# A change to a kernel

A Trainium2 kernel in raw Bass. Each change is traced through the code before it is run; then its result is given, and at the end why.

## The inputs

From the reference program:

~~~python
D_MODEL = 1024
BATCH = 1
SEQ = 512
DEPTH = 2
NORM_EPS = 1e-6
N_BUCKETS = 32
MAX_DISTANCE = 128
N_ATTN_HEADS = 8
SSM_HEADS = 8
SSM_HEAD_DIM = 64
SSM_D_INNER = SSM_HEADS * SSM_HEAD_DIM
SSM_GROUPS = 2
SSM_STATE = 128
SSM_CONV = 4
SSM_CHUNK = 128
SSM_CONV_CH = SSM_D_INNER + 2 * SSM_GROUPS * SSM_STATE
DSA_HEADS = N_ATTN_HEADS
DSA_HEAD_DIM = 64
IDX_HEADS = 4
IDX_DIM = 64
DSA_TOPK = 256
DSA_Q_BLOCK = 128
EVEN_SPLITS = (SSM_D_INNER, SSM_CONV_CH, SSM_HEADS, DSA_HEADS * DSA_HEAD_DIM, DSA_HEAD_DIM, DSA_HEAD_DIM, IDX_HEADS * IDX_DIM, IDX_DIM, IDX_HEADS)
EVEN_COLS = sum(EVEN_SPLITS)
EVEN_MIX = SSM_D_INNER + DSA_HEADS * DSA_HEAD_DIM
NSA_HEADS = N_ATTN_HEADS
NSA_KV_GROUPS = 2
NSA_HEAD_DIM = 128
NSA_KV_DIM = NSA_KV_GROUPS * NSA_HEAD_DIM
CMP_BLOCK = 32
CMP_STRIDE = 16
SEL_BLOCK = 64
SEL_TOPN = 16
WINDOW = 512
NSA_Q_BLOCK = 32
ODD_SPLITS = (NSA_HEADS * NSA_HEAD_DIM,) + (NSA_KV_DIM,) * 6 + (3 * NSA_HEADS,)
ODD_COLS = sum(ODD_SPLITS)
~~~

The reference program's inputs, by name, type and shape:

~~~text
x: float32 [1, 512, 1024]
rel_bias: float32 [32, 8]
attn_norm: float32 [2, 1024]
ffn_norm: float32 [2, 1024]
even_w_in: float32 [1, 1024, 2508]
even_conv_w: float32 [1, 4, 1024]
even_conv_b: float32 [1, 1024]
even_dt_bias: float32 [1, 8]
even_a_log: float32 [1, 8]
even_d_skip: float32 [1, 8]
even_ssm_norm: float32 [1, 512]
even_q_norm: float32 [1, 64]
even_k_norm: float32 [1, 64]
even_w_out: float32 [1, 1024, 1024]
odd_w_in: float32 [1, 1024, 2584]
odd_q_norm: float32 [1, 128]
odd_kc_norm: float32 [1, 128]
odd_ks_norm: float32 [1, 128]
odd_kw_norm: float32 [1, 128]
odd_cmp_pos_k: float32 [1, 32, 128]
odd_cmp_pos_v: float32 [1, 32, 128]
odd_cmp_k_w1: float32 [1, 4096, 128]
odd_cmp_k_w2: float32 [1, 128, 128]
odd_cmp_v_w1: float32 [1, 4096, 128]
odd_cmp_v_w2: float32 [1, 128, 128]
odd_w_out: float32 [1, 1024, 1024]
moe_router_group: float32 [2, 1024, 4]
moe_router_expert: float32 [2, 4, 1024, 8]
moe_w_gate: float32 [2, 32, 1024, 512]
moe_w_up: float32 [2, 32, 1024, 512]
moe_w_down: float32 [2, 32, 512, 1024]
~~~

## The kernel

This version passes the check below. Parts that the changes do not touch are left out, as marked.

~~~python
from contextlib import ExitStack, contextmanager
import numpy as np
import concourse.bass as bass
from concourse import mybir
F32 = mybir.dt.float32
BF16 = mybir.dt.bfloat16
I32 = mybir.dt.int32
ALU = mybir.AluOpType
ACT = mybir.ActivationFunctionType
AX = mybir.AxisListType
P = 128
SEQ, DM = 512, 1024
NT = SEQ // P
KD = DM // P
# ... lines 15 to 48 left out
NE = MG * EPG
FF = 512
NA = 2 * SEQ
CAP = 64
NX = (NA - 1) // (CAP + 1)
# ... lines 54 to 56 left out
FH = FF // 2
EW = 2 * KD * FF + (FF // P) * DM
RING = 3
# ... lines 60 to 62 left out
O_X = RING * EW
O_HT = O_X + NT * DM
O_ROWS = O_HT + KD * SEQ
# ... lines 66 to 76 left out
def wait_apart(eng, *waits):
    waits = [(sem, value if isinstance(value, int) else eng.to_reg(value)) for sem, value in waits]
    if not isinstance(waits[0][1], int):
        eng.wait_ge(waits[0][0], 1)
    for sem, value in waits:
        eng.wait_ge(sem, value)
class Chain:
    def __init__(self, eng, sem):
        self.eng, self.sem, self.n, self.term = eng, sem, 0, None
    def __call__(self, ins):
        self.n += 1
        ins.then_inc(self.sem, 1)
# ... lines 89 to 92 left out
    def loose(self, ins):
        self.n += 1
        ins.then_inc(self.sem, 1)
    def enter(self, i, per_trip):
        self.term, self.start, self.per = i * per_trip, self.n, per_trip
# ... lines 98 to 114 left out
def past(name):
    return COUNTS_ON[name][1] if name in COUNTS_ON else 0
# ... lines 117 to 126 left out
def bcast_rows(ap, n, parts=P):
    return bass.AP(ap.tensor, ap.offset, [[0, parts], [1, n]])
def split(ap, *dims):
    names = "abcd"[:len(dims)]
    return ap.rearrange(f"p ({' '.join(names)}) -> p {' '.join(names)}", **dict(zip(names, dims)))
def build(nc, ins, out):
    ctx = ExitStack()
    with ctx:
        ctx.enter_context(nc.allow_non_contiguous_dma(reason="small parameters, channels onto partitions"))
        env = Env(nc, ctx)
        sb, S = env.sb, env.s
        dram = lambda name, shape: nc.dram_tensor(name, shape, F32, kind="Internal").ap()
        arena = sb("arena", [P, ARENA])
        bank = [ctx.enter_context(nc.psum_tensor(f"bank{n}", [P, 512], F32)) for n in range(8)]
        def at(off, *dims):
            n = int(np.prod(dims))
            return split(arena[:, off:off + n], *dims) if len(dims) > 1 else arena[:, off:off + n]
# ... lines 144 to 151 left out
        score_base = sb("score_base", [P, SEQ])
# ... lines 153 to 158 left out
        gain = sb("gain", [P, DM])
# ... lines 160 to 162 left out
        hT = at(O_HT, KD, SEQ)
        rows = at(O_ROWS, NT, DM)
        NORM = {"n0": 0, "m0n": 1, "n2": 2, "m1n": 3}
        TURN = {"n0": 0, "eo": 1, "m0n": 2, "n2": 3, "oo": 4, "m1n": 5}
        def rows_ready(eng, tag, tiles):
            eng.wait_ge(S("norm_row"), NT * NORM[tag] + tiles)
# ... lines 169 to 173 left out
        def norm_pool(pool, tag):
            for i in range(NT):
# ... lines 176 to 178 left out
                nc.gpsimd.tensor_scalar(s_, s_, 1.0 / DM, EPS, ALU.mult, ALU.add).then_inc(S("norm_ms"), 1)
                pool.wait_ge(S("norm_ms"), n)
                nc.gpsimd.tensor_tensor(rstd[:, i:i + 1], s_, nhalf[:, 0:1], ALU.pow).then_inc(S("norm_rstd"), 1)
        def norm_row(dve, tag, i):
            dve.wait_ge(S("norm_rstd"), NT * NORM[tag] + i + 1)
            dve.wait_ge(S("gain_in"), 16 * (NORM[tag] + 1))
            nc.vector.scalar_tensor_tensor(rows[:, i, :], xt[:, i, :], rstd[:, i:i + 1], gain[:], ALU.mult,
                                           ALU.mult).then_inc(S("norm_row"), 1)
        def norm_turns(dve, tag):
            for i in range(NT):
                turn_evac(dve, tag, hT, i, 1)
# ... lines 190 to 205 left out
        def turn_evac(eng, tag, dst, i, half):
            eng.wait_ge(S("turned"), 2 * NT * TURN[tag] + 2 * i + half + 1)
            d = dst[:, 4 * half:4 * half + 4, i * P:(i + 1) * P]
            b = split(bank[(2 * i + half) % 4][:, :], 4, P)
            ins_ = nc.vector.tensor_copy(d, b) if half else nc.scalar.activation(d, b, ACT.Copy)
            ins_.then_inc(S(f"turn_out{half}"), 1)
# ... lines 212 to 218 left out
        class Attention:
# ... lines 220 to 237 left out
            def macros_ago(self, it, m, k):
                return self.sem("o"), self.m0 + it * M + m - k + 1 + O_FIRST
# ... lines 240 to 280 left out
            def act(self, act):
                if self.first:
                    act.sem_inc(self.sem("pt"), 2)
                with self.loop(act) as (it, v):
                    for t in range(self.U + 2):
                        if t >= 2:
# ... lines 287 to 292 left out
                            nc.scalar.activation(self.pT[0:w, t % 2, 0:nk, :], split(bank[2 + t % 2][0:w, 0:nk * P], nk, P),
                                                 ACT.Copy).then_inc(self.sem("pt"), 1)
# ... lines 295 to 306 left out
            def dve(self, dve, link):
# ... lines 308 to 310 left out
                with self.loop(dve, link) as (it, v):
                    for t in range(self.U + 5):
                        if t < self.U:
# ... lines 314 to 317 left out
                            first = i == 0 and b == 0
                            wait_apart(dve, (self.sem("qk"), n + 1), (self.sem("tr"), n + 1),
                                       *([(self.sem("biases"), self.staged(it, s))] if first else []))
# ... lines 321 to 327 left out
                        if t >= 5:
                            s, i, b, br = self.units[t - 5]
                            if b == self.NB - 1:
                                m = NT * s + i
                                dve.wait_ge(self.sem("coef"), self.m0 + it * M + m + 1)
                                dve.wait_ge(self.sem("pv"), self.u0 + it * self.U + t - 5 + 3)
                                self.finish(self, dve, link, v, s, m, i).then_inc(self.sem("o"), 1)
            def stage(self, act, it, s):
                wait_apart(act, (self.sem("o"), self.m0 + (it - 1) * M + (s + 1) * NT + O_FIRST))
                nc.scalar.activation(self.queries[s], self.q_of(it, s), ACT.Copy).then_inc(self.sem("queries"), 1)
                nc.scalar.activation(self.biases[s][..., ::-1], self.b_of(it, s), ACT.Copy).then_inc(self.sem("biases"), 1)
# ... lines 339 to 362 left out
        def outproj_dve(dve, tag, next_tag):
            for half in range(2):
                for i in range(NT):
# ... lines 366 to 368 left out
                    nc.vector.tensor_tensor(xs, xs, bank[4 + n % 4][:, :], ALU.add).then_inc(S(f"{tag}_add"), 1)
# ... lines 370 to 439 left out
        def even_sp(sp):
            for i in range(NT):
                sp.dma_start(xt[:, i, :], ins["x"][0, i * P:(i + 1) * P, :]).then_inc(S("x_in"), 16)
            sp.dma_start(gain[:], bcast_rows(ins["attn_norm"][0, :], DM)).then_inc(S("gain_in"), 16)
            load_chunk(sp, 0, EV_CHUNKS, w_in, ew, "ep", CHUNK_JOBS)
            sp.wait_ge(S("relb_ones"), 1)
            sp.dma_start(relb[0:NB, :], ins["rel_bias"]).then_inc(S("table_in"), 16)
            sp.dma_start(table[0:NB + 1, :], ins["bucket_table"]).then_inc(S("table_in"), 16)
            load_chunk(sp, 1, EV_CHUNKS, w_in, ew, "ep", CHUNK_JOBS)
            sp.dma_start(conv_b[:], ins["even_conv_b"][0].rearrange("(c p) -> p c", p=P)).then_inc(S("par_in"), 16)
            for k in range(TAPS):
                sp.dma_start(conv_w[:, k, :],
                             ins["even_conv_w"][0, k].rearrange("(c p) -> p c", p=P)).then_inc(S("par_in"), 16)
            for t_, name in ((dt_bias, "even_dt_bias"), (a_log, "even_a_log"), (d_skip, "even_d_skip")):
                sp.dma_start(t_[:], bcast_rows(ins[name][0], SH)).then_inc(S("par_in"), 16)
            for n, name in enumerate(("even_q_norm", "even_k_norm")):
                for half in range(2):
                    sp.dma_start(head_gain[half * HD:(half + 1) * HD, n:n + 1],
                                 ins[name][0].rearrange("(p c) -> p c", c=1)).then_inc(S("par_in"), 16)
# ... lines 459 to 465 left out
            sp.dma_start(ssm_gain, bcast_rows(ins["even_ssm_norm"][0], DI)).then_inc(S("ssm_gain_in"), 16)
            sp.wait_ge(S("ep_mm"), J_END)
            sp.dma_start(e_wo[0], ins["even_w_out"][0, :, 0:512].rearrange("(k p) c -> p k c", p=P)).then_inc(S("eo_w0"), 16)
            sp.dma_start(e_wo[1], ins["even_w_out"][0, :, 512:1024].rearrange("(k p) c -> p k c", p=P)).then_inc(S("eo_w1"), 16)
# ... lines 470 to 610 left out
        def even_act(act):
# ... lines 612 to 614 left out
            for half in range(2):
                act.wait_ge(S("bias_mm"), half + 1)
                nc.scalar.activation(brow[0:HEADS, half * 512:(half + 1) * 512], bank[4 + half][0:HEADS, :],
                                     ACT.Copy).then_inc(S("brow"), 1)
# ... lines 619 to 625 left out
            nc.scalar.activation(ikB[HD:P, :], bank[J_IK][HD:P, :], ACT.Copy).then_inc(S("ep_ev"), 1)
            ev(J_IW, iw[:], split(bank[J_IW][:, 0:NT * IH], NT, IH)).then_inc(S("ep_ev"), 1)
            turned(act, "n0")
            for u, (i, h) in enumerate(SC):
# ... lines 630 to 633 left out
                nc.scalar.activation(relu[:, u % 2, 0:L], bank[4 + u % 2][:, 0:L], ACT.Relu,
                                     scale=float(ID * IH) ** -0.5).then_inc(S("ix_relu"), 1)
# ... lines 636 to 668 left out
            for i in range(NT):
                act.wait_ge(S("tok_turned"), 2 * i + 1)
                nc.scalar.activation(xtok[:, i, :], bank[4][:, :], ACT.Copy).then_inc(S("tok_out"), 1)
                act.wait_ge(S("tok_turned"), 2 * i + 2)
                nc.scalar.activation(btok[:, i, :], bank[5][:, 0:SG * SN], ACT.Copy).then_inc(S("tok_out"), 1)
# ... lines 674 to 677 left out
            for i in range(NT):
# ... lines 679 to 685 left out
                nc.scalar.activation(qrows[:, i, :], bank[4 + i % 2][:, :], ACT.Copy).then_inc(S("ep_ev"), 1)
# ... lines 687 to 694 left out
            nc.scalar.activation(kA[0:HD, :], bank[0][0:HD, :], ACT.Copy, scale=head_gain[0:HD, 1:2]).then_inc(S("qk_out"), 1)
            nc.scalar.activation(kB[HD:P, :], bank[0][HD:P, :], ACT.Copy, scale=head_gain[HD:P, 1:2]).then_inc(S("qk_out"), 1)
# ... lines 697 to 708 left out
        def even_pool(pool):
# ... lines 710 to 753 left out
            def head_norm(n, sums):
                pool.wait_ge(S("ssq"), n + 1)
                g_.tensor_scalar(sums, sums, 1.0 / HD, EPS, ALU.mult, ALU.add).then_inc(S("ssq_ms"), 1)
# ... lines 757 to 759 left out
            for i in range(NT):
                pool.wait_ge(S("y_sq"), 2 * i + 2)
                g_.tensor_scalar(ssg[:], ssg[:], 1.0 / (DI // SG), EPS, ALU.mult, ALU.add).then_inc(S("y_ms"), 1)
# ... lines 763 to 769 left out
        def even_dve(dve, link):
# ... lines 771 to 775 left out
            for u, (i, h) in enumerate(SC):
# ... lines 777 to 779 left out
                v_.scalar_tensor_tensor(sc, relu[:, u % 2, 0:L], iw[:, i, h:h + 1],
                                        score_base[:, SEQ - L:] if h == 0 else sc, ALU.mult, ALU.add).then_inc(S("ix_acc"), 1)
# ... lines 782 to 803 left out
            def key_sums():
                dve.wait_ge(S("sq"), 1)
                v_.tensor_reduce(ssq[:, :, HEADS:HEADS + 1], kjunk, AX.X, ALU.add).then_inc(S("ssq"), 1)
            def query_sums(i):
                dve.wait_ge(S("sq"), i + 2)
                v_.tensor_reduce(ssq[:, i, 0:HEADS], split(junk[:, i, :], HEADS, HD), AX.X, ALU.add).then_inc(S("ssq"), 1)
# ... lines 810 to 819 left out
            for i in range(NT):
# ... lines 821 to 823 left out
                v_.tensor_tensor(to_end[:], alast[:], acum[:, i, :], ALU.subtract).then_inc(S("alast"), 1)
# ... lines 825 to 842 left out
                for g in range(SG):
                    dve.wait_ge(S("decay"), 2 * i + g + 1)
                    dve.wait_ge(S("cbm"), i + 1)
                    v_.tensor_tensor(seg[:, g], seg[:, g], cbm[:, g:g + 1, :].broadcast_to((P, 4, P)), ALU.mult).then_inc(S("mt"), 1)
# ... lines 847 to 853 left out
                if i < NT - 1:
# ... lines 855 to 857 left out
                    else:
                        link(v_.tensor_tensor(split(state, SH, SD), split(state, SH, SD), heads_bc(cdecay[:], SD), ALU.mult))
                        v_.tensor_tensor(state, state, bank[2][:, :], ALU.add).then_inc(S("state"), 1)
# ... lines 861 to 877 left out
            for q in range(2):
                v_.tensor_tensor(krn[:, :, q * HD:(q + 1) * HD], kvd[:, :, 0:HD],
                                 ssq[:, :, HEADS:HEADS + 1].broadcast_to((P, NT, HD)), ALU.mult).then_inc(S("kn"), 1)
# ... lines 881 to 890 left out
        def loop_pairs(eng, link=None):
# ... lines 892 to 952 left out
        def odd_sp(sp):
            sp.wait_ge(S("m_x"), 2 * NT)
            for n, name in enumerate(("odd_cmp_k_w1", "odd_cmp_v_w1")):
                sp.dma_start(cw1[n], ins[name][0].rearrange("(r d) h -> d r h", d=OD)).then_inc(S(f"cw1_in{n}"), 16)
            for n, name in enumerate(("odd_q_norm", "odd_ks_norm", "odd_kw_norm", "odd_kc_norm")):
                sp.dma_start(qk_gain[:, n:n + 1], ins[name][0].rearrange("(p c) -> p c", c=1)).then_inc(S("opar_in"), 16)
            for n, name in enumerate(("odd_cmp_pos_k", "odd_cmp_pos_v")):
                sp.dma_start(posT[:, n, :], ins[name][0].rearrange("r d -> d r")).then_inc(S("opar_in"), 16)
            for n, name in enumerate(("odd_cmp_k_w2", "odd_cmp_v_w2")):
                sp.dma_start(cw2[:, n, :], ins[name][0]).then_inc(S("opar_in"), 16)
# ... lines 963 to 965 left out
            load_bias(sp, "T_in1")
            sp.wait_ge(S("op_mm"), past("op_mm") + K_Q)
            sp.dma_start(o_wo[1], ins["odd_w_out"][0, :, 512:1024].rearrange("(k p) c -> p k c", p=P)).then_inc(S("oo_w1"), 16)
            sp.wait_ge(S("op_mm"), past("op_mm") + K_END)
# ... lines 970 to 976 stand in the diff
            turn_pe(pe, "n2", lambda i, k: rows[:, i, k * P:(k + 1) * P], lambda e, i: rows_ready(e, "n2", i + 1))
            turned(pe, "n2")
            def job(n, runs):
                if n >= 4:
                    pe.wait_ge(S("op_ev"), past("op_ev") + n - 3)
                for o, lhs, rhs in runs:
                    for k in range(KD):
                        mm = nc.tensor.matmul(o, lhs(k), rhs(k), start=(k == 0), stop=(k == KD - 1))
                mm.then_inc(S("op_mm"), 1)
            def tokens(n, w, i, cols):
                job(n, [(bank[n % 4][:, 0:cols], lambda k: hT[:, k, i * P:(i + 1) * P], lambda k: w[:, k, 0:cols])])
# ... lines 988 to 1047 left out
        def odd_act(act):
# ... lines 1049 to 1051 left out
            def ev(n, dst, src):
                act.wait_ge(S("op_mm"), past("op_mm") + n + 1)
                nc.scalar.activation(dst, src, ACT.Copy).then_inc(S("op_ev"), 1)
# ... lines 1055 to 1078 left out
            nc.scalar.activation(kc_rows, split(bank[4][0:NC, 0:OG * OD], OG, OD), ACT.Copy).then_inc(S("kc_raw"), 1)
            act.wait_ge(S("c_rows"), past("c_rows") + 2)
            nc.scalar.activation(vc, split(bank[5][0:NC, 0:OG * OD], OG, OD), ACT.Copy).then_inc(S("kc_raw"), 1)
            ev_queries(1)
            act.wait_ge(S("kc_turned"), past("kc_turned") + 1)
            nc.scalar.activation(kcT, split(bank[7][:, 0:OG * NC], OG, NC), ACT.Copy, scale=qk_gain[:, 3:4]).then_inc(S("kcT"), 1)
            act.wait_ge(S("qscale"), past("qscale") + 1)
            for half in range(2):
                for i in range(NT):
                    n = NT * half + i
                    act.wait_ge(S("oq_turned"), past("oq_turned") + n + 1)
                    nc.scalar.activation(oqT[:, 4 * half:4 * half + 4, i * P:(i + 1) * P], split(bank[2 + n % 2][:, :], 4, P),
                                         ACT.Copy, scale=qk_gain[:, 0:1]).then_inc(S("oq_out"), 1)
# ... lines 1092 to 1098 left out
        def odd_pool(pool):
# ... lines 1100 to 1103 left out
            def head_rstd(n, done, cols):
                pool.wait_ge(S("oss"), past("oss") + done)
                o = oss[:, :, cols]
                g_.tensor_scalar(o, o, 1.0 / OD, EPS, ALU.mult, ALU.add).then_inc(S("oss_ms"), 1)
# ... lines 1108 to 1112 left out
            g_.tensor_scalar(kc_ss[:], kc_ss[:], 1.0 / OD, EPS, ALU.mult, ALU.add).then_inc(S("kc_ms"), 1)
# ... lines 1114 to 1118 left out
        def odd_dve(dve, link):
# ... lines 1120 to 1133 left out
            for q in range(2):
                for g in range(OG):
                    src = cT[:, q, g, :]
                    win = bass.AP(src.tensor, src.offset, [list(src.ap[0]), [1, CB], [CS, NC]])
                    v_.tensor_tensor(blk[q][:, :, g * NC:(g + 1) * NC], win,
                                     posT[:, q, :].unsqueeze(2).broadcast_to((P, CB, NC)), ALU.add).then_inc(S("blk"), 1)
# ... lines 1140 to 1144 left out
            def query_squares(half):
                for i in range(NT):
# ... lines 1147 to 1149 left out
                    v_.tensor_reduce(oss[:, i, 4 * half:4 * half + 4], split(qjunk, 4, OD), AX.X, ALU.add).then_inc(S("oss"), 1)
# ... lines 1151 to 1163 left out
            v_.tensor_reduce(kc_ss[:].unsqueeze(2), kc_sq, AX.X, ALU.add).then_inc(S("kc_ss"), 1)
            dve.wait_ge(S("kc_rstd"), past("kc_rstd") + 1)
            v_.tensor_tensor(kc_rows, kc_rows, kc_ss[:].unsqueeze(2).broadcast_to((NC, OG, OD)), ALU.mult).then_inc(S("kc_n"), 1)
# ... lines 1167 to 1174 left out
        def loop_heads(eng, link=None):
# ... lines 1176 to 1212 left out
        odd_att = Attention("oa", [[o_compressed(i), o_branch(i, 0), o_branch(i, 1)] for i in range(NT)],
                            loop_heads, HEADS // STAGES,
                            [at(O_CT + n * SEQ, SEQ) for n in range(STAGES)],
# ... lines 1216 to 1218 left out
                            o_work, odd_weigh, odd_finish, before=even_att)
        router_w = [sb(f"router_w{n}", [P, KD, NR]) for n in range(2)]
        dest = sb("dest", [P, 2, NT], I32)
        weight = sb("weight", [P, 2, NT])
# ... lines 1223 to 1236 stand in the diff
        r0 = 2 * EW + 2 * KD * FF
        lgt = at(r0, NT, NR); r0 += NT * NR
        cand = at(r0, NT, EPG); r0 += NT * EPG
        eqs = at(r0, NT, EPG); r0 += NT * EPG
        oh_g = at(r0, NT, MG); r0 += NT * MG
        es = at(r0, NT, EPG); r0 += NT * EPG
        oh_e = at(r0, 2, NT, EPG); r0 += 2 * NT * EPG
        prod = at(r0, 2 * NT, NE); r0 += 2 * NT * NE
        oh = at(r0, 2, NT, NE); r0 += 2 * NT * NE
        oh_sum = split(arena[:, r0:r0 + NT * NE // 2].bitcast(BF16), NT, NE); r0 += NT * NE // 2
        before = at(r0, NT, NE); r0 += NT * NE
        load = at(r0, NE); r0 += NE
        xn = at(r0, NE); r0 += NE
        xend = at(r0, NE); r0 += NE
        xrow = at(r0, NE); r0 += NE
        cmp_ = at(r0, NE, MORE); r0 += NE * MORE
        cmpx = at(r0, NX, NE); r0 += NX * NE
        more_f = at(r0, 1 + NX); r0 += 1 + NX
        small = at(r0, 12, NT); r0 += 12 * NT
        pos = at(r0, 2 * NT); r0 += 2 * NT
        base = at(r0, 2 * NT); r0 += 2 * NT
# ... lines 1258 to 1264 stand in the diff
                sp.dma_start(wgu[u][:, n].rearrange("p (h j) f -> p h (j f)", h=2), src).then_inc(S(f"{t}_wgu{u}"), 16)
        def down_weights(sp, t, layer, e, u):
            src = ins["moe_w_down"][layer, bass.ds(e, 1)].rearrange("e (h p j) d -> p (e h) (j d)", h=2, j=2)
            sp.dma_start(wd[u].rearrange("p (h j) d -> p h (j d)", h=2), src).then_inc(S(f"{t}_wd{u}"), 16)
        def weights(sp, t, layer, e, u):
# ... lines 1270 to 1285 stand in the diff
        def turn_rows():
            for j in range(4):
                mm = nc.tensor.transpose(bank[0][:, j * P:(j + 1) * P], xe[:, j::4], ident[:])
            return mm
        def copy_x():
            return nc.scalar.activation(xeT, split(bank[0][:, :], 4, P), ACT.Copy)
        def gate_up_mms(u):
            for n in range(KD):
                half, j = n // 4, n % 4
                for fh in range(2):
                    mm = nc.tensor.matmul(bank[1][fh * CAP:(fh + 1) * CAP, :], xeT[:, j, half * CAP:(half + 1) * CAP],
                                          wgu[u][:, :, n, fh * FH:(fh + 1) * FH], start=(n == 0), stop=(n == KD - 1))
            return mm
        def turn_hidden():
            for j in range(2):
                mm = nc.tensor.transpose(bank[2][:, j * P:(j + 1) * P], hid[:, j::2], ident[:])
            return mm
        def down_mms(u):
            for n in range(FF // P):
                fh, j = n // 2, n % 2
                for dh in range(2):
                    mm = nc.tensor.matmul(bank[3][dh * CAP:(dh + 1) * CAP, :], hidT[:, j, fh * CAP:(fh + 1) * CAP],
                                          wd[u][:, n, dh * 512:(dh + 1) * 512], start=(n == 0), stop=(n == FF // P - 1))
            return mm
        def store_y(act, t, layer, u, blk_n):
# ... lines 1311 to 1316 stand in the diff
            eng.wait_ge(S(f"{x}_step"), j * X_STEPS + 1 + step)
        def ones_for(dve, t, c, link):
            wait_apart(dve, (S(f"{t}_picked"), c + 1))
            pick_ones(link).then_inc(S(f"{t}_ones"), 1)
        def picked(pe, t, c):
            pe.wait_ge(S(f"{t}_ones"), c + 1)
            pe.wait_ge(S(f"{t}_rows"), c + 1)
            pick_rows().then_inc(S(f"{t}_picked"), 1)
        def rows_out(act, t, c):
            act.wait_ge(S(f"{t}_picked"), c + 2)
# ... lines 1327 to 1348 left out
        def silu(act, t, c):
            act.wait_ge(S(f"{t}_gu"), c + 1)
            act.wait_ge(S(f"{t}_hid"), c + 1)
            nc.scalar.activation(act_g, bank[1][:, 0:FH], ACT.Silu).then_inc(S(f"{t}_g"), 1)
        def y_out(act, t, layer, c, cu, u, blk_n):
            act.wait_ge(S(f"{t}_dn"), c + 2)
            act.wait_ge(S(f"{t}_yout{u}"), 16 * (cu + 1))
            nc.scalar.activation(yb[:, u, :], bank[3][:, :], ACT.Copy).then_inc(S(f"{t}_y"), 1)
            act.wait_ge(S(f"{t}_y"), c + 2)
            store_y(act, t, layer, u, blk_n)
        def hidden(dve, t, c):
            dve.wait_ge(S(f"{t}_g"), c + 1)
            dve.wait_ge(S(f"{t}_hturn"), c + 1)
            nc.vector.tensor_tensor(hid, act_g, bank[1][:, FH:2 * FH], ALU.mult).then_inc(S(f"{t}_hid"), 1)
        def hid_out(dve, t, c):
            dve.wait_ge(S(f"{t}_hturn"), c + 2)
            nc.vector.tensor_copy(hidT, split(bank[2][:, 0:2 * P], 2, P)).then_inc(S(f"{t}_hT"), 1)
# ... lines 1366 to 1372 stand in the diff
                    link.leave(TRIPS)
            for u in range(NE - RING * TRIPS):
                e = RING * TRIPS + u
                body(e, e + L * NE, TRIPS + L * uses(u), u, NE - 1 - e)
        def uses(u):
            return TRIPS + (1 if u < NE - RING * TRIPS else 0)
        def fence(eng, t, L):
            for u in range(RING):
                eng.wait_ge(S(f"{t}_yout{u}"), 32 * uses(u) * (L + 1) + 16)
        def further(eng, t, layer, body, first=None, last=None, none=None):
            eng.wait_ge(S("m_routed"), past("m_routed") + layer + 1)
            n = eng.value_load(more_i[0:1, 0:1], min_val=0, max_val=NX)
            with eng.If(n > 0):
                fence(eng, t, layer)
                if first:
                    first()
                if body:
                    with eng.Fori(0, NX) as j:
                        with eng.If(n > j):
                            body(j)
                        with eng.Else():
                            eng.nop()
                        eng.nop()
                if last:
                    last(n)
            with eng.Else():
                if none:
                    none()
                else:
                    eng.nop()
            eng.nop()
        def moe_sp(sp, L, mixed, prev_norm, att):
            t, x = "m", f"mx{L}"
            rows_ready(sp, prev_norm, NT)
            sp.dma_start(gain[:], bcast_rows(ins["ffn_norm"][L, :], DM)).then_inc(S("gain_in"), 16)
            sp.dma_start(router_w[L][:, :, 0:MG], ins["moe_router_group"][L].rearrange("(k p) g -> p k g", p=P)).then_inc(S(f"{t}_rw"), 16)
            for g in range(MG):
                sp.dma_start(router_w[L][:, :, MG + g * EPG:MG + (g + 1) * EPG],
                             ins["moe_router_expert"][L, g].rearrange("(k p) e -> p k e", p=P)).then_inc(S(f"{t}_rw"), 16)
# ... lines 1412 to 1418 left out
            def next_weights(c, u):
                sp.wait_ge(S(f"{t}_gu"), c + 1 + L * NE)
                gate_up_weights(sp, t, L, c + RING, u)
                sp.wait_ge(S(f"{t}_dn"), c + 2 + L * NE)
                down_weights(sp, t, L, c + RING, u)
            with sp.Fori(0, TRIPS - 1) as it:
                for u in range(RING):
                    next_weights(it * RING + u, u)
            for u in range(NE - RING * TRIPS):
                next_weights(RING * (TRIPS - 1) + u, u)
            if L == 0:
                odd_early(sp)
            def body(j):
# ... lines 1432 to 1438 stand in the diff
            if L == 0:
                pe.sem_inc(S(f"{t}_dn"), 1)
                pe.sem_inc(S(f"{t}_hturn"), 1)
                pe.sem_inc(S(f"{t}_xturn"), 1)
                pe.sem_inc(S(f"{t}_picked"), 1)
            def route(i):
# ... lines 1445 to 1448 left out
                for k in range(KD):
                    mm = nc.tensor.matmul(bank[4][:, i * NR:(i + 1) * NR], hT[:, k, i * P:(i + 1) * P], router_w[L][:, k, :],
                                          start=(k == 0), stop=(k == KD - 1))
                if i == NT - 1:
                    mm.then_inc(S(f"{t}_rmm"), 1)
            turn_pe(pe, f"m{L}n", lambda i, k: rows[:, i, k * P:(k + 1) * P], lambda e, i: rows_ready(e, f"m{L}n", i + 1), route)
            pe.wait_ge(S(f"{t}_oh"), past("m_oh") + L + 1)
            for i in range(NT):
                for j in range(i + 1):
                    mm = nc.tensor.matmul(bank[5][:, i * NE:(i + 1) * NE], (tri_strict if j == i else onesb)[:], oh_sum[:, j, :],
                                          start=(j == 0), stop=(j == i))
# ... lines 1460 to 1465 stand in the diff
            def body(e, c, cu, u, after):
                gate_up(pe, t, c, cu, u)
                if after >= 1:
                    x_turn(pe, t, c + 1)
# ... lines 1470 to 1473 left out
            per_expert(pe, L, body)
            def more(j):
                x_step(pe, x, j, X_ONES)
                pick_rows().then_inc(S(f"{x}_step"), 1)
                x_step(pe, x, j, X_ROWS)
                turn_rows().then_inc(S(f"{x}_step"), 1)
                x_step(pe, x, j, X_XT)
                pe.wait_ge(S(f"{x}_wgu0"), 32 * (j + 1))
                gate_up_mms(0).then_inc(S(f"{x}_step"), 1)
                x_step(pe, x, j, X_HID)
                turn_hidden().then_inc(S(f"{x}_step"), 1)
                x_step(pe, x, j, X_HT)
                pe.wait_ge(S(f"{x}_wd0"), 16 * (j + 1))
                down_mms(0).then_inc(S(f"{x}_step"), 1)
            further(pe, t, L, more)
        def moe_act(act, L, x_ready):
            t, x = "m", f"mx{L}"
            if L == 0:
                act.sem_inc(S(f"{t}_xT"), 1)
                act.sem_inc(S(f"{t}_y"), 1)
                act.sem_inc(S(f"{t}_rows"), 1)
                for u in range(RING):
                    act.sem_inc(S(f"{t}_yout{u}"), 16)
# ... lines 1497 to 1502 stand in the diff
            nc.scalar.activation(small[:, 8, :], small[:, 8, :], ACT.Exp).then_inc(S(f"{t}_exp"), 1)
            rows_out(act, t, L * NE)
            x_out(act, t, L * NE)
            rows_out(act, t, L * NE + 1)
            def body(e, c, cu, u, after):
# ... lines 1508 to 1513 left out
            per_expert(act, L, body)
            def more(j):
                x_step(act, x, j, X_PICKED)
                copy_picked().then_inc(S(f"{x}_step"), 1)
                x_step(act, x, j, X_TURN)
                copy_x().then_inc(S(f"{x}_step"), 1)
                x_step(act, x, j, X_GU)
                nc.scalar.activation(act_g, bank[1][:, 0:FH], ACT.Silu).then_inc(S(f"{x}_step"), 1)
                x_step(act, x, j, X_DN)
                nc.scalar.activation(yb[:, 0, :], bank[3][:, :], ACT.Copy).then_inc(S(f"{x}_y"), 1)
                act.wait_ge(S(f"{x}_y"), j + 1)
                store_y(act, x, L, 0, NE + j)
                act.wait_ge(S(f"{x}_yout0"), 32 * (j + 1))
                act.sem_inc(S(f"{x}_step"), 1)
            further(act, t, L, more, first=lambda: act.wait_ge(S(f"{x}_zero"), 16))
# ... lines 1529 to 1540 stand in the diff
                    for k in range(2):
                        nc.gpsimd.indirect_dma_start(
                            out=y_rows[:, k, i, :], out_offset=None, in_=y_d[L][0:n_rows, :],
                            in_offset=bass.IndirectOffsetOnAxis(ap=dest[:, k, i:i + 1], axis=0)).then_inc(S(f"{t}_yin{i}"), 16)
            def all_made(n):
                wait_apart(pool, (S(f"{x}_step"), n * X_STEPS + 1))
                fetch(ROWS)
            def none():
                fence(pool, t, L)
                fetch(NE * CAP)
            further(pool, t, L, None, zero_rows, all_made, none)
        def moe_dve(dve, L, link):
            t, x = "m", f"mx{L}"
            v_ = nc.vector
# ... lines 1555 to 1561 stand in the diff
            def bc(ap, n):
                return ap.unsqueeze(2).broadcast_to((P, NT, n))
            def first_max(vals, n, mx, onehot):
                link(v_.tensor_reduce(mx.unsqueeze(2), vals, AX.X, ALU.max))
                link(v_.tensor_tensor(eqs[:, :, 0:n], vals, bc(mx, n), ALU.is_equal))
                link(v_.scalar_tensor_tensor(cand[:, :, 0:n], eqs[:, :, 0:n], -100.0,
                                             iota32[:, 0:n].unsqueeze(1).broadcast_to((P, NT, n)), ALU.mult, ALU.add))
                link(v_.tensor_reduce(small[:, 11, :].unsqueeze(2), cand[:, :, 0:n], AX.X, ALU.min))
                link(v_.tensor_tensor(onehot, cand[:, :, 0:n], bc(small[:, 11, :], n), ALU.is_equal))
            first_max(gl_, MG, small[:, 4, :], oh_g)
            v_.tensor_tensor(small[:, 0:4, :].rearrange("p g i -> p i g"), gl_, bc(small[:, 4, :], MG), ALU.subtract).then_inc(S(f"{t}_d"), 1)
            pg = prod[:, 0:NT, :].rearrange("p i (e g) -> p i e g", g=MG)
            link(v_.tensor_tensor(pg, el_.rearrange("p i g e -> p i e g"), oh_g.unsqueeze(2).broadcast_to((P, NT, EPG, MG)), ALU.mult))
# ... lines 1575 to 1578 left out
            v_.tensor_tensor(small[:, 8, :], small[:, 6, :], small[:, 5, :], ALU.subtract).then_inc(S(f"{t}_d"), 1)
# ... lines 1580 to 1583 left out
            v_.tensor_tensor(oh_sum, oh[:, 0], oh[:, 1], ALU.add).then_inc(S(f"{t}_oh"), 1)
# ... lines 1585 to 1601 left out
            for k in range(2):
                (link if k else link.loose)(v_.tensor_tensor(
                    split(prod.rearrange("p a b -> p (a b)"), 2, NT, NE)[:, k], oh[:, k], before, ALU.mult))
            link(v_.tensor_reduce(pos.unsqueeze(2), prod, AX.X, ALU.add))
            for tab, o in ((row_off[:], base), (xrow, xbase)):
                link(v_.tensor_tensor(prod, ohf, tab.unsqueeze(1).broadcast_to((P, 2 * NT, NE)), ALU.mult))
                link(v_.tensor_reduce(o.unsqueeze(2), prod, AX.X, ALU.add))
            link(v_.tensor_scalar(over, pos, float(CAP), None, ALU.is_ge))
            link(v_.tensor_tensor(xbase, xbase, base, ALU.subtract))
            link(v_.tensor_tensor(xbase, xbase, over, ALU.mult))
            link(v_.tensor_tensor(pos, pos, base, ALU.add))
            link(v_.tensor_tensor(dest_f[:], pos, xbase, ALU.add))
# ... lines 1614 to 1619 stand in the diff
            link(v_.tensor_reduce(more_f[:, 1:].unsqueeze(2), cmpx, AX.X, ALU.add))
            link(v_.tensor_copy(more_f[:, 0:1], xend[:, NE - 1:NE]))
            link(v_.tensor_scalar(more_i[:], more_f, float(NE - 1), None, ALU.min))
            dve.sem_inc(S(f"{t}_routed"), 1)
            def body(e, c, cu, u, after):
                if after >= 2:
                    ones_for(dve, t, c + 2, link)
                hidden(dve, t, c)
                hid_out(dve, t, c)
            per_expert(dve, L, body, link)
# ... lines 1630 to 1636 stand in the diff
                nc.vector.tensor_tensor(hid, act_g, bank[1][:, FH:2 * FH], ALU.mult).then_inc(S(f"{x}_step"), 1)
                x_step(dve, x, j, X_HTURN)
                nc.vector.tensor_copy(hidT, split(bank[2][:, 0:2 * P], 2, P)).then_inc(S(f"{x}_step"), 1)
            further(dve, t, L, more)
            for i in range(NT):
                dve.wait_ge(S(f"{t}_yin{i}"), 32 * (L + 1))
                for k in range(2):
                    v_.scalar_tensor_tensor(xt[:, i, :], y_rows[:, k, i, :], weight[:, k, i:i + 1], xt[:, i, :],
                                            ALU.mult, ALU.add).then_inc(S(f"{t}_x"), 1)
# ... lines 1646 to 1705 left out
~~~

## The check

Each version is built for the chip and then run in the instruction-level simulator with its race detector on. The run must end, and the outputs must be finite and agree with the reference within bounds. A version can fail by a data race, a semaphore race, a deadlock, NaN or inf, wrong values, a read of memory that it has not written, or a refusal by the build. The simulator fills memory that was never written with NaN and refuses most reads of bytes that still belong to an earlier tile. The race detector takes semaphore waits and drains, with what follows from them, as order. Queue order serves between TensorE's matmuls and transposes, except in the row-tile case below; on another engine it does not order a compute instruction's write after an earlier compute instruction's read, whatever the distance. It also counts as data races, when nothing orders them, two engines on one PSUM bank and 32-partition quadrant, reads included; two matmuls from different row tiles of one tiling mode into one bank and quadrant; and two Pool instructions in which different Q7 cores both read or both write the same 16 partitions, the cores being counted from each operand's start partition. A wait on an engine's compute instruction covers its earlier compute instructions. Most reads of SBUF or PSUM bytes last written under another tensor's name are refused, padding included.

## Change 1, to the kernel above

~~~diff
--- before.py
+++ after.py
@@ -970,7 +970,6 @@
             sp.dma_start(o_wo[0], ins["odd_w_out"][0, :, 0:512].rearrange("(k p) c -> p k c", p=P)).then_inc(S("oo_w0"), 16)
         def odd_early(sp):
             sp.wait_ge(S("m_dn"), RING * TRIPS + 1)
-            sp.dma_start(gain[:], bcast_rows(ins["attn_norm"][1, :], DM)).then_inc(S("gain_in"), 16)
             for c in range(3):
                 load_chunk(sp, c, OD_CHUNKS, w_odd, ow, "op", OD_JOBS)
         def odd_pe(pe):
@@ -1223,14 +1222,22 @@
         more_i = sb("more_i", [P, 1 + NX], I32)
         dest_f = sb("dest_f", [P, 2 * NT])
         blk_rows = sb("blk_rows", [P, CAP])
-        xe = at(O_HT, 512)
-        xeT = at(O_HT + 512, 4, P)
-        hidT = at(O_HT + 1024, 2, P)
-        act_g = at(O_HT + 1280, FH)
-        hid = at(O_HT + 1536, FH)
-        yb = at(O_HT + 1792, RING, 512)
-        same = at(O_HT + 3328, 2, NT, CAP)
-        pick = at(O_HT + 3328 + 2 * NT * CAP, NT, CAP)
+        def half_of(ap):
+            return ap.bitcast(BF16)
+        HB = DM // 2
+        spare = [at(O_HT + n * HB, HB) for n in range(8)]
+        parts = [[half_of(gain[:, 0:HB]), half_of(gain[:, HB:DM]), half_of(score_base[:]), half_of(spare[4])],
+                 [half_of(spare[n]) for n in range(4)],
+                 [half_of(spare[5]), half_of(spare[6]), half_of(spare[7]), half_of(at(O_ROWS, HB))]]
+        m0 = O_ROWS + HB
+        pick = split(half_of(at(m0, NT * CAP // 2)), NT, CAP); m0 += NT * CAP // 2
+        xe = at(m0, 512); m0 += 512
+        xeT = at(m0, 4, P); m0 += 512
+        hidT = at(m0, 2, P); m0 += 256
+        act_g = at(m0, FH); m0 += FH
+        hid = at(m0, FH); m0 += FH
+        yb = at(m0, RING, 512); m0 += RING * 512
+        assert m0 <= O_ROWS + NT * DM
         y_rows = at(O_HT, 2, NT, DM)
         wgu = [at(u * EW, 2, KD, FF) for u in range(RING)]
         wd = [at(u * EW + 2 * KD * FF, FF // P, DM) for u in range(RING)]
@@ -1258,7 +1265,7 @@
         xbase = at(r0, 2 * NT); r0 += 2 * NT
         over = at(r0, 2 * NT); r0 += 2 * NT
         onesr = at(r0, NE); r0 += NE
-        assert r0 <= RING * EW and 3328 + 3 * NT * CAP <= KD * SEQ
+        assert r0 <= RING * EW
         def gate_up_weights(sp, t, layer, e, u):
             for n, name in enumerate(("moe_w_gate", "moe_w_up")):
                 src = ins[name][layer, bass.ds(e, 1)].rearrange("e (h p j) f -> p (e h) (j f)", h=2, j=4)
@@ -1270,16 +1277,21 @@
             gate_up_weights(sp, t, layer, e, u)
             down_weights(sp, t, layer, e, u)
         def pick_ones(link):
-            link(nc.vector.tensor_tensor(
-                same.rearrange("p a b c -> p (a b) c"), dest_f[:].unsqueeze(2).broadcast_to((P, 2 * NT, CAP)),
-                blk_rows[:].unsqueeze(1).broadcast_to((P, 2 * NT, CAP)), ALU.is_equal))
-            link(nc.vector.tensor_scalar(blk_rows[:], blk_rows[:], float(CAP), None, ALU.add))
-            return nc.vector.tensor_tensor(pick, same[:, 0], same[:, 1], ALU.add)
+            for i in range(NT):
+                first = nc.vector.tensor_scalar(pick[:, i, :], blk_rows[:], dest_f[:, i:i + 1], None, ALU.is_equal)
+                (link if i == NT - 1 else link.loose)(first)
+            for i in range(NT):
+                both = nc.vector.scalar_tensor_tensor(pick[:, i, :], blk_rows[:], dest_f[:, NT + i:NT + i + 1],
+                                                      pick[:, i, :], ALU.is_equal, ALU.add)
+                link.loose(both) if i < NT - 1 else link(both)
+            return nc.vector.tensor_scalar(blk_rows[:], blk_rows[:], float(CAP), None, ALU.add)
         def pick_rows():
-            for i in range(NT):
-                for h in range(2):
-                    mm = nc.tensor.matmul(bank[4][h * CAP:(h + 1) * CAP, :], pick[:, i, :], rows[:, i, h * 512:(h + 1) * 512],
-                                          start=(i == 0), stop=(i == NT - 1))
+            for part in range(3):
+                for i in range(NT):
+                    for h in range(2):
+                        mm = nc.tensor.matmul(bank[4][h * CAP:(h + 1) * CAP, :], pick[:, i, :],
+                                              parts[part][i][:, h * 512:(h + 1) * 512],
+                                              start=(part == 0 and i == 0), stop=(part == 2 and i == NT - 1))
             return mm
         def copy_picked():
             return nc.scalar.activation(xe, bank[4][:, :], ACT.Copy)
@@ -1311,6 +1323,21 @@
             d = y_d[layer].rearrange("(b s) (h c) -> b h s c", s=CAP, h=2)[bass.ds(blk_n, 1)]
             for h in range(2):
                 act.dma_start(d[:, h].rearrange("b s c -> (b s) c"), yb[h * CAP:(h + 1) * CAP, u, :]).then_inc(S(f"{t}_yout{u}"), 16)
+        def high_part(act, t, L, i):
+            nc.scalar.activation(parts[0][i], rows[:, i, :], ACT.Copy).then_inc(S(f"{t}_hi"), 1)
+        def middle_part(act, t, L, i):
+            if i < NT - 1:
+                act.wait_ge(S(f"{t}_rest"), (NT - 1) * L + i + 1)
+            else:
+                act.wait_ge(S(f"{t}_rest_last"), L + 1)
+            nc.scalar.activation(parts[1][i], rows[:, i, :], ACT.Copy).then_inc(S(f"{t}_mid"), 1)
+        def rest(eng, op, t, L, i):
+            eng.wait_ge(S(f"{t}_hi"), NT * L + i + 1)
+            op(rows[:, i, :], rows[:, i, :], parts[0][i],
+               ALU.subtract).then_inc(S(f"{t}_rest" if i < NT - 1 else f"{t}_rest_last"), 1)
+        def low_part(eng, op, t, L, i):
+            eng.wait_ge(S(f"{t}_mid"), NT * L + i + 1)
+            op(parts[2][i], rows[:, i, :], parts[1][i], ALU.subtract).then_inc(S(f"{t}_lo"), 1)
         (X_ONES, X_PICKED, X_ROWS, X_TURN, X_XT, X_GU, X_G, X_HID, X_HTURN, X_HT, X_DN, X_Y) = range(1, 13)
         X_STEPS = 12
         def x_step(eng, x, j, step):
@@ -1366,7 +1393,7 @@
         def per_expert(eng, L, body, link=None):
             with eng.Fori(0, TRIPS) as it:
                 if link:
-                    link.enter(it, 2 * RING)
+                    link.enter(it, 2 * NT * RING)
                 for u in range(RING):
                     body(it * RING + u, it * RING + u + L * NE, it + L * uses(u), u, 2)
                 if link:
@@ -1432,7 +1459,10 @@
                 sp.wait_ge(S(f"{x}_step"), j * X_STEPS + 1)
                 e = sp.value_load(more_i[0:1, bass.ds(j + 1, 1)], min_val=0, max_val=NE - 1)
                 weights(sp, x, L, e, 0)
-            further(sp, t, L, body)
+            further(sp, t, L, body, last=lambda n: wait_apart(sp, (S(f"{x}_step"), n * X_STEPS + 1)))
+            if L == 0:
+                sp.wait_ge(S(f"{t}_picked"), NE + 1)
+                sp.dma_start(gain[:], bcast_rows(ins["attn_norm"][1, :], DM)).then_inc(S("gain_in"), 16)
         def moe_pe(pe, L):
             t, x = "m", f"mx{L}"
             pe.sem_inc(S(f"{x}_step"), 1)
@@ -1460,6 +1490,9 @@
             for j in range(NT):
                 mm = nc.tensor.matmul(bank[6][:, 0:NE], onesb[:], oh_sum[:, j, :], start=(j == 0), stop=(j == NT - 1))
             mm.then_inc(S(f"{t}_cnt"), 1)
+            pe.wait_ge(S(f"{t}_hi"), NT * (L + 1))
+            pe.wait_ge(S(f"{t}_mid"), NT * (L + 1))
+            pe.wait_ge(S(f"{t}_lo"), NT * (L + 1))
             picked(pe, t, L * NE)
             x_turn(pe, t, L * NE)
             picked(pe, t, L * NE + 1)
@@ -1497,6 +1530,14 @@
             norm_act(act, f"m{L}n", x_ready)
             for i in range(NT):
                 turn_evac(act, f"m{L}n", hT, i, 0)
+                if i == 0:
+                    rows_ready(act, f"m{L}n", NT)
+                if i < NT - 1:
+                    high_part(act, t, L, i)
+            act.wait_ge(S(f"{t}_rmm"), past("m_rmm") + L + 1)
+            high_part(act, t, L, NT - 1)
+            for i in range(NT):
+                middle_part(act, t, L, i)
             act.wait_ge(S(f"{t}_d"), 2 * L + 1)
             nc.scalar.activation(small[:, 0:4, :], small[:, 0:4, :], ACT.Exp).then_inc(S(f"{t}_exp"), 1)
             act.wait_ge(S(f"{t}_d"), 2 * L + 2)
@@ -1529,12 +1570,17 @@
         def moe_pool(pool, L):
             t, x = "m", f"mx{L}"
             norm_pool(pool, f"m{L}n")
+            rest(pool, nc.gpsimd.tensor_tensor, t, L, NT - 1)
+            for i in range(NT):
+                if i == NT - 1:
+                    pool.wait_ge(S(f"{t}_lo"), NT * L + 1)
+                low_part(pool, nc.gpsimd.tensor_tensor, t, L, i)
             pool.wait_ge(S(f"{t}_dest"), past("m_dest") + L + 1)
             def zero_rows():
-                nc.gpsimd.memset(y_rows[:, 0, 0, :], 0.0).then_inc(S(f"{x}_zeroed"), 1)
+                nc.gpsimd.memset(at(EW, DM), 0.0).then_inc(S(f"{x}_zeroed"), 1)
                 pool.wait_ge(S(f"{x}_zeroed"), 1)
                 pool.dma_start(y_d[L][NE * CAP:, :].rearrange("(a p) c -> p a c", p=4 * NX),
-                               y_rows[0:4 * NX, 0, 0:1, :].broadcast_to((4 * NX, CAP // 4, DM))).then_inc(S(f"{x}_zero"), 16)
+                               at(EW, 1, DM)[0:4 * NX].broadcast_to((4 * NX, CAP // 4, DM))).then_inc(S(f"{x}_zero"), 16)
                 pool.wait_ge(S(f"{x}_zero"), 16)
             def fetch(n_rows):
                 for i in range(NT):
@@ -1555,7 +1601,10 @@
             if L == 0:
                 dve.sem_inc(S(f"{t}_hid"), 1)
                 dve.sem_inc(S(f"{t}_hT"), 1)
-            norm_turns(dve, f"m{L}n")
+            for i in range(NT):
+                turn_evac(dve, f"m{L}n", hT, i, 1)
+                if i >= 1:
+                    rest(dve, v_.tensor_tensor, t, L, i - 1)
             dve.wait_ge(S(f"{t}_rmm"), past("m_rmm") + L + 1)
             link(v_.tensor_copy(lgt, split(bank[4][:, 0:NT * NR], NT, NR)))
             gl_, el_ = lgt[:, :, 0:MG], lgt[:, :, MG:].rearrange("p i (g e) -> p i g e", g=MG)
@@ -1614,6 +1663,7 @@
             link(v_.tensor_copy(blk_rows[:], first_rows[:]))
             v_.tensor_copy(dest[:].rearrange("p k i -> p (k i)"), dest_f[:]).then_inc(S(f"{t}_dest"), 1)
             dve.wait_ge(S(f"{t}_dest"), past("m_dest") + L + 1)
+            dve.wait_ge(S(f"{t}_lo"), NT * L + 1)
             for c in range(2):
                 ones_for(dve, t, L * NE + c, link)
             link(v_.tensor_tensor(cmpx, xend.unsqueeze(1).broadcast_to((P, NX, NE)), iota32[:, 0:NX].unsqueeze(2).broadcast_to((P, NX, NE)), ALU.is_le))
@@ -1630,7 +1680,7 @@
             more_link = Chain(dve, S(f"{x}_chain"))
             def more(j):
                 dve.wait_ge(S(f"{x}_step"), j * X_STEPS + 1)
-                more_link.enter(j, 2)
+                more_link.enter(j, 2 * NT)
                 pick_ones(more_link).then_inc(S(f"{x}_step"), 1)
                 more_link.leave(NX)
                 x_step(dve, x, j, X_G)
~~~

### Trace

1. Hunks in diff order.
- `odd_early`: the DMA of `attn_norm[1]` into `gain` is removed.
- Buffers: three sets of bf16 `parts` in `gain`, `score_base`, `spare[0..7]` (at `O_HT`) and the first 512 words of `rows`. `pick` becomes bf16. `xe`, `xeT`, `hidT`, `act_g`, `hid`, `yb` move to `O_ROWS + 512` onward. `same` disappears, and the assert loses its `same` term.
- `pick_ones`: eight per-tile ops plus the `blk_rows` step. `pick_rows`: 24 bf16 matmuls into bank 4.
- New `high_part`, `middle_part`, `rest`, `low_part`, with semaphores `m_hi`, `m_mid`, `m_rest`, `m_rest_last`, `m_lo`.
- `link.enter` becomes `2 * NT * RING`; `more_link.enter` becomes `2 * NT`.
- `moe_sp`: a `last` wait, then the `gain` DMA for L=0.
- `moe_pe`: waits on the three parts. `moe_act`, `moe_pool`, `moe_dve` issue the splits. The `zero_rows` source moves to `at(EW, DM)`.

2. Space. `hT` is 8*512 = 4096 words and `spare[n]` is exactly `hT[:, n, :]`. From `O_ROWS`: 512 + 128 (pick) + 512 + 512 + 256 + 256 + 256 + 1536 = 3968, and `rows` is 4096. The assert holds. Each part is 512 fp32 words, so 1024 bf16, and `parts[part][i][:, h*512:(h+1)*512]` stays inside.

3. Does `high_part` overwrite something still needed? `gain` is read by `norm_row` on VectorE. ScalarE runs `rows_ready(act, ..., NT)` before its first `high_part`, so all four norm rows are complete; `score_base`'s printed reads on VectorE are earlier still. `spare[4]` is `hT` k=4, which the router matmuls read. `high_part(…, NT - 1)` follows `act.wait_ge(S("m_rmm"), …)`, and that increment sits on the last router matmul. `spare[0..3]` for the middle parts come after the same wait.

4. Does `rest` change `rows` before TensorE has transposed them? On VectorE `rest(…, i - 1)` follows `turn_evac(…, i, 1)`, which waits for `turned` at 2i+2 within the norm, so tile i-1 is transposed. For i=1,2,3 it alters tiles 0,1,2. Tile 3 is altered by GpSimd after `m_hi` reaches NT*L+4, which ScalarE posts after `m_rmm`. It also waits for `m_hi`, so the high part has been read out. VectorE's own earlier write of that row is ordered through ScalarE's `rows_ready`.

5. Cycle among the four engines? ScalarE evacuates half 0 of tiles 0..3, posting `m_hi` 1,2,3 after tiles 0,1,2. VectorE evacuates tile 1 and then needs `m_hi` 1; after tile 3 it needs `m_hi` 3. TensorE needs the evacuations, then posts `m_rmm`. ScalarE posts `m_hi` 4; GpSimd posts `m_rest_last`; ScalarE posts `m_mid` 1..4; GpSimd posts `m_lo` 1..4. VectorE proceeds to routing meanwhile. No arrow returns.
For L=1, `m_rest` wants 3+i+1 and VectorE posts three per layer; `m_rest_last` wants 2; `m_hi`, `m_mid`, `m_lo` run 5..8. Each name has a single incrementing engine, so no wait can be met by another's count.

6. `low_part(3)` writes `rows[0]` words 0..511. `pool.wait_ge(S("m_lo"), NT * L + 1)` first completes `low_part(0)`, the last reader of `rows[0]`; `middle_part(0)` is earlier. Parts 0..2 go to `spare[5..7]`, free since `m_rmm`, which `m_mid` implies.

7. `pick` lies in words 512..639, inside `rows[0]`. VectorE waits for `m_lo` at NT*L+1, enough for that row only. Is the rest protected? `xe` starts at 640 and reaches `rows[1]`, but it is written after `m_picked`, and TensorE picks after `m_lo` reaches NT*(L+1). The later buffers follow from `xe`.

8. `pick_ones`: four equalities, three `loose` and the fourth `link`; that wait covers all four before they are read. Four `scalar_tensor_tensor` ops follow, the last one linked, so `blk_rows` is not stepped under an earlier read. Chain count is 4+4 = 8 = 2*NT; three experts per trip give 24 = `2 * NT * RING`, and `more` has 8. The returned op carries `m_ones`, which covers the earlier writes. The next `ones_for` waits `m_picked` c+1, ordering both the new read of `blk_rows` and the overwrite of `pick`.

9. Operands. `tensor_scalar` takes an fp32 `[P,1]` scalar and writes bf16 to SBUF. Mixed fp32/bf16 inputs are elementwise on VectorE and GpSimd, all in SBUF. Matmul operands are both bf16, K=128, and N=512 fills one bank. `start` occurs on part 0, i 0 for each half; the halves are partitions 0..63 and 64..127, and the Trainium skill's PSUM page limits the clear to the quadrants written, so the second start leaves the first half's sum alone. Three bf16 pieces of about 8 bits each cover fp32's 24, so the selected rows keep their values.

10. Moved `gain` load. Overflow picks also read `gain`. SP's `last` waits `x_step` at n*12+1, after every overflow pick; the main picks are covered by `m_picked` NE+1 (one initial plus NE). With n=0 the second wait suffices. `gain_in` is still the third load, and nothing that raises `x_step` or `m_picked` needs it, so no cycle. At L=1 the `ffn_norm` load waits for `n2` rows, later than these picks.

11. `zero_rows` at word EW, the head of `wgu[1]`. The fence waits for every `m_yout`, so TensorE has finished slot 1; overflow weights use slot 0. Could `odd_early`, issued earlier on SP, have put odd weights there? The definition of `ow` is left out. Its guard, `m_dn` at RING*TRIPS+1, clears slot 2 in every case; whether slot 1 is used depends on NE and on `ow`, whose definition is unseen. Three chunks of 8*512 words total 12288 = EW, which would fit slot 2 alone, but that is not proof. Nothing printed shows an overlap.

12. `fetch` overwrites all of `O_HT` and `O_ROWS`, hence the parts that lie there, `pick` and `yb`. `none` goes through `fence` (every y stored, hence every pick done); `all_made` comes after the same fence and waits n*12+1. Both cover TensorE's part reads.

13. Five more semaphore names are created. `COUNTS_ON` shows some are shared, but the total is left out; the limit cannot be checked here.

14. No printed line yields a fault. The riskiest new access is the in-place rewriting of `rows` beneath the transposes and its reuse for the low part, closed by `turned`, `m_hi` and the `m_lo` wait before i=3. Residual risk lies in the unseen placement of `ow` against word EW (a race if they meet) and in the semaphore total. The forecast is a pass.

Verdict before the run: it passes the check (chance of passing: 75 in 100).

### Result

The version passed the check. It also gave the right result on a Trainium2 chip.

## Why change 1 passed

A near version failed with a semaphore race:

~~~text
SemaphoreRace: Pool (I-4930) increments semaphore 209:m_r1 from 3 to 4 and is not ordered after Activation (I-3879)'s wait for it >= 3, which can be met by DVE (I-6125) (incremented it to 3) and also by this update: on hardware the wait may pass after either.
~~~

From that version to this one:

~~~diff
--- before.py
+++ after.py
@@ -1327,9 +1327,13 @@
             nc.scalar.activation(parts[0][i], rows[:, i, :], ACT.Copy).then_inc(S(f"{t}_hi"), 1)
         def middle_part(act, t, L, i):
-            act.wait_ge(S(f"{t}_r1"), NT * L + i + 1)
+            if i < NT - 1:
+                act.wait_ge(S(f"{t}_rest"), (NT - 1) * L + i + 1)
+            else:
+                act.wait_ge(S(f"{t}_rest_last"), L + 1)
             nc.scalar.activation(parts[1][i], rows[:, i, :], ACT.Copy).then_inc(S(f"{t}_mid"), 1)
         def rest(eng, op, t, L, i):
             eng.wait_ge(S(f"{t}_hi"), NT * L + i + 1)
-            op(rows[:, i, :], rows[:, i, :], parts[0][i], ALU.subtract).then_inc(S(f"{t}_r1"), 1)
+            op(rows[:, i, :], rows[:, i, :], parts[0][i],
+               ALU.subtract).then_inc(S(f"{t}_rest" if i < NT - 1 else f"{t}_rest_last"), 1)
         def low_part(eng, op, t, L, i):
             eng.wait_ge(S(f"{t}_mid"), NT * L + i + 1)
@@ -1569,11 +1573,13 @@
             rest(pool, nc.gpsimd.tensor_tensor, t, L, NT - 1)
             for i in range(NT):
+                if i == NT - 1:
+                    pool.wait_ge(S(f"{t}_lo"), NT * L + 1)
                 low_part(pool, nc.gpsimd.tensor_tensor, t, L, i)
             pool.wait_ge(S(f"{t}_dest"), past("m_dest") + L + 1)
             def zero_rows():
-                nc.gpsimd.memset(y_rows[:, 0, 0, :], 0.0).then_inc(S(f"{x}_zeroed"), 1)
+                nc.gpsimd.memset(at(EW, DM), 0.0).then_inc(S(f"{x}_zeroed"), 1)
                 pool.wait_ge(S(f"{x}_zeroed"), 1)
                 pool.dma_start(y_d[L][NE * CAP:, :].rearrange("(a p) c -> p a c", p=4 * NX),
-                               y_rows[0:4 * NX, 0, 0:1, :].broadcast_to((4 * NX, CAP // 4, DM))).then_inc(S(f"{x}_zero"), 16)
+                               at(EW, 1, DM)[0:4 * NX].broadcast_to((4 * NX, CAP // 4, DM))).then_inc(S(f"{x}_zero"), 16)
                 pool.wait_ge(S(f"{x}_zero"), 16)
             def fetch(n_rows):
~~~

The place where the near version broke is the split of `rest` over two engines: VectorE subtracts tiles 0 to 2, GpSimd tile 3, and ScalarE waits per tile in `middle_part`. The passing code gives each engine its own name: `S(f"{t}_rest" if i < NT - 1 else f"{t}_rest_last")`, with waits `(NT - 1) * L + i + 1` and `L + 1`.

The near version posted both to `m_r1`. For L=0, ScalarE waits >= 3 before reading `rows[:, 2, :]`. GpSimd's `rest` waits only for `m_hi` 4, which ScalarE posts before any `middle_part`. Nothing makes VectorE's third increment precede GpSimd's, so GpSimd could supply the count while tile 2 is not yet subtracted. The message names this: Pool (I-4930), 3 to 4, against Activation (I-3879)'s wait, met by DVE (I-6125). In that run DVE came first; the other order was not run. The other two edits in the diff, the `m_lo` wait before the last `low_part` and the new place of the zeroed rows, do not touch `m_r1`, so they are not what this message reports.

The rule behind the message: an increment that could meet a wait, but that the wait does not count, must be ordered after the wait or after the increments that it counts. With separate names, only VectorE can satisfy `m_rest`, whose updates follow its own order, and only GpSimd `m_rest_last`. At L=1 the waits are 4, 5, 6 and 2. The passing version also gave the right result on the chip.

The trace in hindsight. The forecast was right. Step 5 decided it: "Each name has a single incrementing engine" is exactly what the near version lacked; recounted, VectorE posts three and GpSimd one per layer. Step 11 rested on the left-out definition of `ow`, and its chunk size and "in every case" on lines not printed (`TRIPS`). Step 5 left out the `rows_ready` arrow, whose `norm_row` calls are left out; step 10's "n2" for L=1 is likewise an unseen argument. Step 13 could not count the semaphores. The pass settles step 13's doubt, as the build went through. It settles step 11's only for the paths the test took; whether an overflow block ran is not shown.

To carry over. When a per-tile loop is divided between two engines and a third waits tile by tile, check that the waited semaphore is raised by one engine only, or that the other engine's increments are ordered after the waits they could satisfy or after the increments that those waits count.
